# A change to a kernel

A Trainium2 kernel in Tile for eight cores. Each change is traced through the code before it is run; then its result is given, and at the end why.

## The inputs

From the reference program:

~~~python
D_MODEL = 1024
BATCH = 1
SEQ = 1024
DEPTH = 1
CHUNK = 64
HEAD_DIM = 64
RWKV_WIDTH = D_MODEL // 2
ATT_WIDTH = D_MODEL - RWKV_WIDTH
MIX_WIDTH = RWKV_WIDTH + ATT_WIDTH
RWKV_HEADS = RWKV_WIDTH // HEAD_DIM
ATT_HEADS = ATT_WIDTH // HEAD_DIM
KV_HEADS = 2
GROUP = ATT_HEADS // KV_HEADS
KV_WIDTH = KV_HEADS * HEAD_DIM
WINDOW = 128
WINDOW_CHUNKS = WINDOW // CHUNK
DECAY_LORA = 32
ICLR_LORA = 32
VALUE_LORA = 32
GATE_LORA = 96
D_FF = 2816
CONV_WIDTH = 3
N_ATT_COLS = ATT_WIDTH + 2 * KV_WIDTH
N_RWKV_COLS0 = 3 * RWKV_WIDTH + DECAY_LORA + ICLR_LORA + GATE_LORA
N_RWKV_COLS = N_RWKV_COLS0 + VALUE_LORA
N_IN0 = N_ATT_COLS + N_RWKV_COLS0
N_IN = N_ATT_COLS + N_RWKV_COLS
RMS_EPS = 1e-6
LNX_EPS = 64e-5
NEG_INF = -1e30
kernel_name = "hybrid_rwkv7_swa_sink_convffn_adaln"
~~~

The reference program's inputs, by name, type and shape, before any split over the cores:

~~~text
x: bfloat16 [1, 1024, 1024]
c: bfloat16 [1, 1024]
ada_w: bfloat16 [1, 1024, 6144]
ada_b: bfloat16 [1, 6144]
norm_mix_g: bfloat16 [1, 1024]
norm_ffn_g: bfloat16 [1, 1024]
w_in0: bfloat16 [1024, 2464]
w_in: bfloat16 [0, 1024, 2496]
shift_mu0: bfloat16 [1696]
shift_mu: bfloat16 [0, 1728]
rwkv_w0: bfloat16 [1, 512]
rwkv_w_up: bfloat16 [1, 32, 512]
rwkv_a0: bfloat16 [1, 512]
rwkv_a_up: bfloat16 [1, 32, 512]
rwkv_v0: bfloat16 [0, 512]
rwkv_v_up: bfloat16 [0, 32, 512]
rwkv_g_up: bfloat16 [1, 96, 512]
rwkv_k_k: bfloat16 [1, 512]
rwkv_k_a: bfloat16 [1, 512]
rwkv_r_k: bfloat16 [1, 8, 64]
rwkv_lnx_g: bfloat16 [1, 512]
rwkv_lnx_b: bfloat16 [1, 512]
attn_q_gain: bfloat16 [1, 64]
attn_k_gain: bfloat16 [1, 64]
attn_sinks: bfloat16 [1, 8]
w_out: bfloat16 [1, 1024, 1024]
ffn_w_up: bfloat16 [1, 1024, 5632]
ffn_conv_w: bfloat16 [1, 3, 5632]
ffn_conv_b: bfloat16 [1, 5632]
ffn_w_down: bfloat16 [1, 2816, 1024]
~~~

## The kernel

This version passes the check below. Parts that the changes do not touch are left out, as marked.

~~~python
import math
import ml_dtypes
import numpy as np
import concourse.bass as bass
import concourse.tile as tile
from concourse import mybir
from concourse.libnrt import logical_to_physical_core_id
from concourse.replica_groups import PhysicalAddress, get_dma_mask_from_physical
BF = mybir.dt.bfloat16
F32 = mybir.dt.float32
U8 = mybir.dt.uint8
ACT = mybir.ActivationFunctionType
OP = mybir.AluOpType
GROUPS = [list(range(8))]
E05 = math.exp(-0.5)
REF = 32.0 * E05
NEG = -1e30
def input_shard_spec():
    s = ("core_a", "core_b", "hbm")
    return {
        "x": (None, s, None),
        "ada_w": (None, None, s),
# ... lines 23 to 54 left out
def kernel(tc, ins, outs):
    nc = tc.nc
    V, A, G, T, SP = nc.vector, nc.scalar, nc.gpsimd, nc.tensor, nc.sync
# ... lines 58 to 66 left out
    with es:
# ... lines 68 to 70 left out
        def after(a, b, kind=mybir.DependencyClass.Sync):
            tc.add_manual_dep(a.ins, b.ins.name, mybir.DependencyInfo(kind, mybir.DependencyReason.DATA), reason="order")
        NOSYNC = mybir.DependencyClass.NoSync
        def bank(dt=F32):
            return ps.tile([128, 512 if dt == F32 else 1024], dt, name="b", tag="b")
        def abank(dt=F32):
            return ps.tile([128, 512 if dt == F32 else 1024], dt, name="a", tag="a", bufs=2)
        def cbank(dt=F32):
            return ps.tile([128, 512 if dt == F32 else 1024], dt, name="c", tag="c", bufs=1)
        def gbank(dt=F32):
            return ps.tile([128, 512 if dt == F32 else 1024], dt, name="g", tag="g", bufs=1)
        p1 = tc.sbuf_pool(name="p1", bufs=1)
        p1p = p1.__enter__()
        pe = tc.sbuf_pool(name="pe", bufs=1, side="right")
        pep = pe.__enter__()
        adaw = pep.tile([128, 8, 768], BF, name="adaw")
        wr = pep.tile([128, 8, 3, 64], BF, name="wr")
        xall = pep.tile([128, 4, 8, 256], BF, name="xall")
        xs = pep.tile([128, 1024], BF, name="xs")
        xsT = pep.tile([128, 8, 128], BF, name="xsT")
        junk = pep.tile([128, 1024], BF, name="junk")
        wl = pep.tile([128, 8, 160], BF, name="wl")
        hown = pep.tile([128, 8, 192], BF, name="hown")
        wa = pep.tile([128, 8, 768], BF, name="wa")
        hT = pep.tile([128, 8, 1088], BF, name="hT")
        xo = p1p.tile([128, 1024], BF, name="xo")
        SP.dma_start(out=xo[:], in_=x[0])
        A.preload_act_table_set("natural_log_exp_and_others")
        crow = p1p.tile([16, 128], BF, name="crow")
# ... lines 100 to 102 left out
        cons = keep.tile([128, 576], BF, name="cons")
        A.dma_start(out=cons[:], in_=cst_d[:])
        adab = p1p.tile([6, 128], BF, name="adab")
# ... lines 106 to 110 left out
        def load_wr(m):
            return SP.dma_start(out=wr[:, :, m, :], in_=wv[:, :, bass.ds(pid * 64 + (768 + 512 * m), 64)])
        load_wr(1)
        NR = 8
        prow = p1p.tile([NR, 128], BF, name="prow")
        V.memset(prow[:], 0.0)
        def dup(eng, row, ap, prow=prow):
            return eng.dma_start(out=prow[row:row + 1, :].rearrange("o (t c) -> o t c", t=2),
                          in_=ap.unsqueeze(0).unsqueeze(0).to_broadcast([1, 2, 64]))
        mu = ins["shift_mu0"]
        R_W0, R_A0, R_KK, R_MR, R_MK, R_MV, R_ML, R_MG = range(8)
        R_KA, R_RK, R_LG, R_LB, R_QG, R_KG = range(6)
        prow2 = p1p.tile([6, 128], BF, name="prow2")
# ... lines 124 to 126 left out
        G.dma_start(out=prow[R_MG:R_MG + 1, 0:96], in_=mu[1600:1696].unsqueeze(0))
        for r, src in ((R_KA, ins["rwkv_k_a"][0, :]), (R_RK, ins["rwkv_r_k"][0, 0, :]), (R_LG, ins["rwkv_lnx_g"][0, :]),
                       (R_LB, ins["rwkv_lnx_b"][0, :]), (R_QG, ins["attn_q_gain"][0, :]), (R_KG, ins["attn_k_gain"][0, :])):
            dup(SP, r, src, prow2)
        lup = p1p.tile([128, 2, 64], BF, name="lup")
# ... lines 132 to 142 left out
        ident32 = keep.tile([128, 128], F32, name="ident32")
        V.tensor_copy(out=ident32[:], in_=ident)
        refp = keep.tile([128, 5], F32, name="refp")
        for i, val in enumerate((REF, -REF, 64e-5, 1e-6, 1.0)):
            G.memset(refp[:, i:i + 1], val)
        wb = cbank()
        def warm(n, behind=None):
            for i in range(n):
                t = T.matmul(wb[:], ident, cons[:, 0:512], start=True, stop=True)
                if behind is not None and i == 0:
                    after(t, behind, NOSYNC)
            return t
        pb = abank(BF)
        T.transpose(pb[:, 0:16], crow[:], ident[0:16, 0:16])
        cT = keep.tile([128, 16], F32, name="cT")
        V.tensor_copy(out=cT[:], in_=pb[:, 0:16])
        cth = p1p.tile([128, 8], F32, name="cth")
        A.activation(out=cth[:], in_=cT[:, 0:8], func=ACT.Exp, scale=-1.0)
        V.tensor_scalar(out=cth[:], in0=cth[:], scalar1=1.0, scalar2=None, op0=OP.add)
        V.reciprocal(out=cth[:], in_=cth[:])
        csil = p1p.tile([128, 8], BF, name="csil")
        V.tensor_tensor(out=csil[:], in0=cth[:], in1=cT[:, 0:8], op=OP.mult)
        ss = p1p.tile([128, 1], F32, name="ss")
# ... lines 166 to 168 left out
        V.tensor_scalar(out=xs[:], in0=xo[:], scalar1=ss[:, 0:1], scalar2=None, op0=OP.mult)
# ... lines 170 to 172 left out
        V.tensor_copy(out=xsT[:], in_=pt[:].rearrange("p (k t) -> p k t", k=8))
        xoT = keep.tile([128, 8, 130], F32, name="xoT")
# ... lines 175 to 184 left out
        m6 = p1p.tile([128, 6], F32, name="m6")
        V.tensor_copy(out=m6[:], in_=pa[:, 0:6])
        pa2 = abank()
        w1_ = warm(7, T.transpose(pa2[0:6, 0:128], m6[:], ident32[:]))
        m6r = keep.tile([6, 128], F32, name="m6r")
# ... lines 190 to 192 left out
        prm = keep.tile([128, 32], F32, name="prm")
        V.tensor_copy(out=prm[:, 0:NR], in_=pp[:, 0:NR])
        def P(i):
            return prm[:, i:i + 1]
        V.tensor_scalar(out=prm[:, 16:21], in0=prm[:, R_MR:R_MG + 1], scalar1=-1.0, scalar2=1.0, op0=OP.mult, op1=OP.add)
        M1 = {R_MR: 16, R_MK: 17, R_MV: 18, R_ML: 19, R_MG: 20}
        V.tensor_scalar(out=prm[:, 21:23], in0=prm[:, R_W0:R_A0 + 1], scalar1=0.5, scalar2=None, op0=OP.mult)
        HW0, HA0 = P(21), P(22)
        mall = keep.tile([48, 128], F32, name="mall")
        with tc.collective(replica_groups=GROUPS, shared_outs=[mall[:], xall[:]], sems=5) as cc:
            def gather(q):
                return cc.remote_dma_broadcast_einops(xall[:, q], xsT[:, 2 * q:2 * q + 2, :].rearrange("p k t -> p (k t)"),
                                                      remote_sem=cc.sems[q], repeat="R p f -> S p R f")
# ... lines 206 to 215 left out
        mod = keep.tile([128, 48], F32, name="mod")
        modi = V.tensor_copy(out=mod[:], in_=pm[:, 0:48])
        SH1, SC1, G1, SH2, SC2, G2 = [mod[:, 8 * s:8 * s + 8] for s in range(6)]
        gs1 = keep.tile([128, 8], F32, name="gs1")
        V.scalar_tensor_tensor(out=gs1[:], in0=SC1, scalar=1.0, in1=cT[:, 8:16], op0=OP.add, op1=OP.mult)
# ... lines 221 to 231 left out
        msk = p1p.tile([128, 1024], U8, name="msk")
# ... lines 233 to 235 left out
        gup = p1p.tile([96, 64], BF, name="gup")
        late.append(SP.dma_start(out=gup[:], in_=ins["rwkv_g_up"][0]))
        amk = p1p.tile([128, 192], BF, name="amk")
        late.append(SP.dma_start(out=amk[:], in_=am_d[bass.ds(pid, 1), :, :].rearrange("o p c -> p (o c)")))
        snk = p1p.tile([128, 8], BF, name="snk")
        late.append(SP.dma_start(out=snk[:], in_=ins["attn_sinks"][0, :].partition_broadcast(128)))
        wout = wp.tile([128, 8, 1024], BF, name="wout")
        late.append(SP.dma_start(out=wout[:], in_=ins["w_out"][0].rearrange("(k p) n -> p k n", p=128)))
        flg = keep.tile([128, 1], F32, name="flg")
        late.append(SP.dma_start(out=flg[:], in_=fl_d[bass.ds(pid, 1), :, :].rearrange("o p c -> p (o c)")))
        cw = ins["ffn_conv_w"]
        frow = keep.tile([128, 2, 128], BF, name="frow")
# ... lines 248 to 252 left out
        g2row = keep.tile([8, 128], BF, name="g2row")
# ... lines 254 to 258 left out
        after(V.tensor_copy(out=lup[64:128], in_=lup[0:64]), htm[0], NOSYNC)
        rset = p1p.tile([128, 512], BF, name="rset")
        G.memset(rset[:], 1.0)
        G.memset(rset[:].rearrange("p (c t) -> p c t", c=8)[:, :, 0:1], 0.0)
        def proj(w_of_k, b, ks, behind=None):
            for k in ks:
                for h in range(2):
                    pl_ = T.matmul(b[64 * h:64 * h + 64, :], w_of_k(k), hT[:, k, 64 + 512 * h:576 + 512 * h],
                                   start=(k == 0), stop=(k == 7))
                    if behind:
                        after(pl_, behind, NOSYNC)
            return pl_
        blkr = (bank(), bank(), bank())
        wlkr = (wl[:, :, 0:64], wr[:, :, 1, :], wr[:, :, 0, :])
        for n, ks in ((0, (0, 1)), (1, (0, 1)), (0, (2, 3)), (1, (2, 3)), (0, (4, 5)), (0, (6, 7)), (1, (4, 5, 6, 7)), (2, range(5))):
            prl = proj(lambda k: wlkr[n][:, k, :], blkr[n], ks)
        vbank = cbank()
        last = [None]
        sti_ = []
        def shift(b, mi, dt=BF):
            st = p1p.tile([128, 514], BF, name=f"st{mi}", tag="st", bufs=2)
# ... lines 280 to 285 left out
            p = p1p.tile([128, 512], dt, name=f"p{mi}")
# ... lines 287 to 291 left out
        th = p1p.tile([128, 512], BF, name="th")
# ... lines 293 to 295 left out
        def lora(wi, src):
            b = abank()
            for h in (0, 64):
                lol = T.matmul(b[h:h + 64, :], lup[h:h + 64, wi, :], src[h:h + 64, :], start=True, stop=True)
                after(lol, prl, NOSYNC)
            return b, lol
# ... lines 302 to 304 left out
        kkr = p1p.tile([128, 512], BF, name="kkr")
        V.tensor_scalar(out=kkr[:], in0=pk[:], scalar1=P(R_KK), scalar2=None, op0=OP.mult)
        ksq = p1p.tile([128, 512], BF, name="ksq")
# ... lines 308 to 314 left out
        tw = p1p.tile([128, 512], F32, name="tw", tag="f0", bufs=1)
        twi = A.activation(out=tw[:], in_=pw[:], func=ACT.Tanh, scale=0.5, bias=HW0)
        V.tensor_scalar(out=tw[:], in0=tw[:], scalar1=-0.5 * E05, scalar2=-0.5 * E05, op0=OP.mult, op1=OP.add)
        ta = p1p.tile([128, 512], BF, name="ta")
        tai = A.activation(out=ta[:], in_=pal[:], func=ACT.Tanh, scale=0.5, bias=HA0)
        nega = p1p.tile([128, 512], BF, name="nega")
        after(sti_[-1], A.activation(out=nega[:], in_=ta[:], func=ACT.Copy, scale=-0.5, bias=-0.5), NOSYNC)
        ngi = G.tensor_tensor(out=nega[:], in0=nega[:], in1=kkr[:], op=OP.mult)
        cum = p1p.tile([128, 512], F32, name="cum", tag="f1", bufs=1)
        cumi = V.tensor_tensor_scan(out=cum[:], data0=rset[:], data1=tw[:], initial=0.0, op0=OP.mult, op1=OP.add)
        rn = p1p.tile([128, 8], F32, name="rn")
        rnb = p1p.tile([128, 8], BF, name="rnb")
        after(V.reciprocal(out=rn[:], in_=pn[:, 0:8]), cumi, NOSYNC)
# ... lines 328 to 331 left out
        prm2 = keep.tile([128, 16], F32, name="prm2")
        after(V.tensor_copy(out=prm2[:, 0:6], in_=pp2[:, 0:6]), rnbi, NOSYNC)
        def P2(i):
            return prm2[:, i:i + 1]
        V.tensor_scalar(out=prm2[:, 8:9], in0=P2(R_KA), scalar1=0.5, scalar2=None, op0=OP.mult)
        V.tensor_scalar(out=prm2[:, 9:10], in0=P2(R_KA), scalar1=-0.5, scalar2=1.0, op0=OP.mult, op1=OP.add)
        V.scalar_tensor_tensor(out=prm2[:, 10:11], in0=P2(R_QG), scalar=0.125, in1=P2(R_KG), op0=OP.mult, op1=OP.mult)
        HKA, FKA = P2(8), P2(9)
        rnp = bank()
# ... lines 341 to 343 left out
        Pt = p1p.tile([128, 8, 68], BF, name="Pt")
        G.memset(Pt[:, :, 3:4], math.exp(REF))
        cum8 = cum[:].rearrange("p (c t) -> p c t", c=8)
        Pc = p1p.tile([128, 8], F32, name="Pc")
        iP = p1p.tile([128, 512], BF, name="iP")
# ... lines 349 to 356 left out
        AR = p1p.tile([128, 2, 512], BF, name="AR")
        s8 = lambda t: t[:].rearrange("p (c t) -> p c t", c=8)
        bt = p1p.tile([128, 512], BF, name="bt")
        V.tensor_tensor(out=nega[:], in0=nega[:], in1=iP[:], op=OP.mult)
        V.tensor_tensor(out=AR[:, 0, :].rearrange("p (c t) -> p c t", c=8), in0=s8(kkr), in1=Pt[:, :, 3:67], op=OP.mult)
        V.tensor_tensor(out=bt[:], in0=rnp[:], in1=nega[:], op=OP.mult)
        V.tensor_tensor(out=AR[:, 1, :].rearrange("p (c t) -> p c t", c=8), in0=s8(pr), in1=Pt[:, :, 4:68], op=OP.mult)
        k2 = p1p.tile([128, 512], BF, name="k2")
        ta2 = p1p.tile([128, 512], BF, name="ta2")
        after(G.tensor_scalar(out=ta2[:], in0=ta[:], scalar1=HKA, scalar2=FKA, op0=OP.mult, op1=OP.add), ngi, NOSYNC)
        G.tensor_tensor(out=k2[:], in0=pk[:], in1=ta2[:], op=OP.mult)
        kt = p1p.tile([128, 512], BF, name="kt")
        kti = G.tensor_tensor(out=kt[:], in0=k2[:], in1=iP[:], op=OP.mult)
        rk = p1p.tile([128, 512], BF, name="rk")
        after(G.tensor_tensor(out=rk[:], in0=pr[:], in1=k2[:], op=OP.mult), kti, NOSYNC)
        G.tensor_scalar(out=rk[:], in0=rk[:], scalar1=P2(R_RK), scalar2=None, op0=OP.mult)
        V.tensor_copy(out=hown[:], in_=hT[:, :, bass.ds(pid * 128, 192)])
        bq = abank()
# ... lines 375 to 379 left out
        Q = [slice(0, 64), slice(64, 128)]
        GB = p1p.tile([128, 8, 2, 64], BF, name="GB")
        GK = p1p.tile([128, 8, 2, 64], BF, name="GK")
        M0 = p1p.tile([128, 8, 64], BF, name="M0")
# ... lines 384 to 391 left out
        mk14 = msk[:, 0:512].rearrange("p (c a t) -> p c a t", c=4, a=2)
        bm = [bank(), bank()]
        bs = [bank(), bank()]
        for h in range(2):
            for _, cl, e in hsubs(h):
                T.matmul(bm[h][Q[e], 64 * cl:64 * cl + 64], AR[Q[h], 0, tsl(cl, e)], bt[Q[h], tsl(cl, e)], start=True, stop=True)
            for _, cl, e in hsubs(h):
                matl = T.matmul(bs[h][Q[e], 128 * cl:128 * cl + 128], bt[Q[h], tsl(cl, e)], AR[Q[h], :, tsl(cl, e)],
                         start=True, stop=True)
            V.copy_predicated(out=M0[:, 4 * h:4 * h + 4, :], mask=mk2[:, 0:4, :],
                              data=bm[h][:, 0:256].rearrange("p (c t) -> p c t", c=4))
            gbi = V.copy_predicated(out=GB[:, 4 * h:4 * h + 4, 0, :], mask=mk14[:, :, 0, :],
                              data=bs[h][:].rearrange("p (c a t) -> p c a t", c=4, a=2)[:, :, 0, :])
        bkv = abank()
        for k in range(8):
            kvl_ = T.matmul(bkv[:, 0:192], wa[:, k, 512:640], hown[:, k, :], start=(k == 0), stop=(k == 7))
            after(kvl_, matl, NOSYNC)
        MR = p1p.tile([128, 8, 3, 64], BF, name="MR", tag="MR", bufs=2)
        pin = lambda a, b: (after(a, b, NOSYNC), a)[1]
        inv0 = V.tensor_tensor(out=MR[:, :, 2, :], in0=GB[:, :, 0, :], in1=i64.unsqueeze(1).to_broadcast([128, 8, 64]), op=OP.add)
        sql = []
        def square(h, m, mt, dst, both=True):
            b = bank()
            for _, cl, e in hsubs(h):
                c = 4 * h + cl
                q_ = T.matmul(b[Q[e], 128 * cl:128 * cl + 64], mt(Q[e], c), m(Q[e], c), start=True, stop=True)
                if both:
                    T.matmul(b[Q[e], 128 * cl + 64:128 * cl + 128], m(Q[e], c), mt(Q[e], c), start=True, stop=True)
            ev = A.copy if h == 0 else V.tensor_copy
            n_ = 2 if both else 1
            sql.append(q_)
            return ev(out=dst[:, 4 * h:4 * h + 4, 0:n_, :], in_=b[:].rearrange("p (c a t) -> p c a t", c=4, a=2)[:, :, 0:n_, :])
        mev = [square(h, lambda q, c: M0[q, c, :], lambda q, c: GB[q, c, 0, :], MR) for h in range(2)]
        pin(inv0, mev[1])
        after(V.scalar_tensor_tensor(out=pv[:], in0=pvb[:], scalar=P(M1[R_MV]), in1=pvs[:, 0:512], op0=OP.mult, op1=OP.add), gbi, NOSYNC)
        def incl(vb):
            for h in range(2):
                pin(V.copy_predicated(out=GB[:, 4 * h:4 * h + 4, 1, :], mask=mk14[:, :, 1, :],
                                  data=bs[h][:].rearrange("p (c a t) -> p c a t", c=4, a=2)[:, :, 1, :]), vb)
        TM = p1p.tile([128, 8, 3, 64], BF, name="TM")
        X = p1p.tile([128, 8, 128], BF, name="X")
        def time_major(h, pb_, ab):
            b = cbank(BF)
            for cl in range(4):
                t1 = slice(128 * cl, 128 * cl + 128)
                for n, src in enumerate((AR[Q[h], 0, t1], bt[Q[h], t1], kt[Q[h], t1], pv[Q[h], t1])):
                    o = 256 * cl + 64 * n
                    pin(T.transpose(b[:, o:o + 64], src, ident[Q[h], Q[h]]), pb_)
            src = b[:].rearrange("p (c n t) -> p c n t", c=4, n=4)
            pin(A.copy(out=X[:, 4 * h:4 * h + 4, 0:64], in_=src[:, :, 0, :]), ab)
            pin(A.copy(out=TM[:, 4 * h:4 * h + 4, :, :], in_=src[:, :, 1:4, :]), ab)
        qT = p1p.tile([128, 4, 128], BF, name="qT")
        A.copy(out=qT[:, 0:2], in_=bq[:, 0:256].rearrange("p (a t) -> p a t", a=2))
        asq = p1p.tile([128, 704], BF, name="asq")
        A.activation(out=asq[:, 0:256], in_=bq[:, 0:256], func=ACT.Square)
        A.activation(out=asq[:, 512:704], in_=bkv[:, 0:192], func=ACT.Square)
        bgo = gbank()
        for k in range(8):
            bgl_ = T.matmul(bgo[0:96, 0:129], wl[:, k, 64:160], hown[:, k, 63:192], start=(k == 0), stop=(k == 7))
            after(bgl_, sql[1], NOSYNC)
        gst = p1p.tile([96, 128], BF, name="gst")
        A.activation(out=gst[:], in_=bgo[0:96, 0:128], func=ACT.Copy, scale=prm[0:96, R_MG:R_MG + 1])
        gl = p1p.tile([96, 128], F32, name="gl")
        V.scalar_tensor_tensor(out=gl[:], in0=bgo[0:96, 1:129], scalar=prm[0:96, 20:21], in1=gst[:], op0=OP.mult, op1=OP.add)
        after(A.activation(out=gl[:], in_=gl[:], func=ACT.Exp, scale=-1.0), log_set, NOSYNC)
        A.activation(out=gl[:], in_=gl[:], func=ACT.Ln, bias=refp[0:96, 4:5])
        gso = p1p.tile([96, 128], BF, name="gso")
        A.activation(out=gso[:], in_=gl[:], func=ACT.Exp, scale=-1.0)
        gall = p1p.tile([96, 8, 128], BF, name="gall")
        with tc.collective(replica_groups=GROUPS, shared_outs=[gall[:]], sems=1) as cc:
            n_ = cc.remote_dma_broadcast_einops(gall[:], gso[:], remote_sem=cc.sems[0], repeat="R p f -> S p R f")
            cc.wait_inc(cc.sems[0], n_, acquire=[gall[:]])
        va = p1p.tile([96, 128], BF, name="va")
        vb = p1p.tile([96, 128], BF, name="vb")
        an = p1p.tile([128, 200], F32, name="an")
        def queries(pb_, ab):
            for a in range(2, 4):
                for k in range(8):
                    pin(T.matmul(bq[:, 128 * a:128 * a + 128], wa[:, k, 128 * a:128 * a + 128],
                                 hown[:, k, 64:192], start=(k == 0), stop=(k == 7)), pb_)
            pin(A.copy(out=qT[:, 2:4], in_=bq[:, 256:512].rearrange("p (a t) -> p a t", a=2)), ab)
            pin(A.activation(out=asq[:, 256:512], in_=bq[:, 256:512], func=ACT.Square), ab)
        def values(pb_, ab):
            b = cbank()
            for j, t_ in enumerate((va, vb)):
                for k in range(8):
                    pin(T.matmul(b[0:96, 128 * j:128 * j + 128], hown[:, k, 96 * j:96 * j + 96], wa[:, k, 640:768],
                                 start=(k == 0), stop=(k == 7)), pb_)
            pin(A.copy(out=va[:], in_=b[0:96, 0:128]), ab)
            pin(A.copy(out=vb[:], in_=b[0:96, 128:256]), ab)
        def norms(aa, pb_, ab):
            for a in aa:
                pin(T.matmul(bkv[:, 192 + 2 * a:194 + 2 * a], asq[:, 128 * a:128 * a + 128], oblk[:, ::64], start=True, stop=True), pb_)
            o = (0, 4) if aa[0] == 0 else (4, 8)
            if aa[0] == 0:
                pin(T.matmul(bkv[:, 200:392], oblk, asq[:, 512:704], start=True, stop=True), pb_)
                pin(A.activation(out=an[:, 8:200], in_=bkv[:, 200:392], func=ACT.Ln, scale=1.0 / 64, bias=refp[:, 3:4]), ab)
                A.activation(out=an[:, 8:200], in_=an[:, 8:200], func=ACT.Exp, scale=-0.5)
            pin(A.activation(out=an[:, o[0]:o[1]], in_=bkv[:, 192 + o[0]:192 + o[1]], func=ACT.Ln, scale=1.0 / 64, bias=refp[:, 3:4]), ab)
            A.activation(out=an[:, o[0]:o[1]], in_=an[:, o[0]:o[1]], func=ACT.Exp, scale=-0.5)
        def akv(pb_, ab):
            b = cbank()
            for h, cl, e in subs:
                c = 4 * h + cl
                pin(T.matmul(b[Q[e], 64 * c:64 * c + 64], GK[Q[e], c, 0, :], TM[Q[e], c, 2, :], start=True, stop=True), pb_)
            pin(A.copy(out=X[:, :, 64:128], in_=b[:].rearrange("p (c t) -> p c t", c=8)), ab)
        def mat1(dst, src, h, pb_, vb):
            b = cbank()
            for _, cl, e in hsubs(h):
                pin(T.matmul(b[Q[e], 128 * cl:128 * cl + 128], src[Q[h], tsl(cl, e)], AR[Q[h], :, tsl(cl, e)],
                             start=True, stop=True), pb_)
            pin(V.copy_predicated(out=dst[:, 4 * h:4 * h + 4, :, :].rearrange("p c a t -> p c (a t)"), mask=mk1,
                                  data=b[:].rearrange("p (c t) -> p c t", c=4)), vb)
        nsnk = p1p.tile([128, 8], F32, name="nsnk")
        pin(V.tensor_scalar(out=nsnk[:], in0=snk[:], scalar1=-1.0, scalar2=None, op0=OP.mult), inv0)
        mx = p1p.tile([128, 8], F32, name="mx")
        nmx = p1p.tile([128, 8], F32, name="nmx")
        den = p1p.tile([128, 8], F32, name="den")
        es_ = p1p.tile([128, 8], F32, name="es_")
        prb = p1p.tile([128, 8, 192], BF, name="prb")
        def score_mm(a, b_, pb_, get=None):
            s = slice(64 * b_, 64 * b_ + 64)
            b = (get or abank)()
            pin(T.matmul(b[:, 0:384].rearrange("p (i t) -> p i t", i=2), ident, amk[:].unsqueeze(1).to_broadcast([128, 2, 192]),
                         start=True, stop=False), pb_)
            for i in range(2):
                sl_ = T.matmul(b[:, 192 * i:192 * i + 192], qT[s, 2 * a + i, :], kT[s, a, :], start=False, stop=(i == 1))
            return b, sl_
        def scores(a, b_, b, vb):
            hs = slice(4 * a + b_, 4 * a + 4, 2)
            pin(V.tensor_reduce(out=mx[:, hs], in_=b[:, 0:384].rearrange("p (i t) -> p i t", i=2), axis=mybir.AxisListType.X, op=OP.max), vb)
            V.scalar_tensor_tensor(out=nmx[:, hs], in0=mx[:, hs], scalar=-1.0, in1=an[:, hs], op0=OP.mult, op1=OP.mult)
            V.tensor_tensor(out=nmx[:, hs], in0=nmx[:, hs], in1=nsnk[:, hs], op=OP.min)
            for i in range(2):
                g = 4 * a + 2 * i + b_
                A.activation(out=prb[:, g, :], in_=b[:, 192 * i:192 * i + 192], func=ACT.Exp, bias=nmx[:, g:g + 1],
                             scale=an[:, g:g + 1], accum_out=den[:, g:g + 1])
        def normalise(a, vb):
            h4 = slice(4 * a, 4 * a + 4)
            pin(V.tensor_tensor(out=es_[:, h4], in0=nmx[:, h4], in1=nsnk[:, h4], op=OP.subtract), vb)
            A.activation(out=es_[:, h4], in_=es_[:, h4], func=ACT.Exp)
            pin(V.tensor_tensor(out=den[:, h4], in0=den[:, h4], in1=es_[:, h4], op=OP.add), vb)
            V.reciprocal(out=den[:, h4], in_=den[:, h4])
            for g in range(4 * a, 4 * a + 4):
                n_ = V.tensor_scalar(out=prb[:, g, :], in0=prb[:, g, :], scalar1=den[:, g:g + 1], scalar2=None, op0=OP.mult)
            return n_
        kT = p1p.tile([128, 2, 192], BF, name="kT")
        def keys(b_, vb):
                pin(V.scalar_tensor_tensor(out=kT[Q[b_], b_, :], in0=bkv[Q[b_], 0:192], scalar=prm2[Q[b_], 10:11], in1=an[Q[b_], 8:200],
                                           op0=OP.mult, op1=OP.mult), vb)
                pin(V.tensor_copy(out=kT[Q[1 - b_], b_, :], in_=kT[Q[b_], b_, :]), vb)
        sb = []
        for n in range(1, 6):
            Mn = p1p.tile([128, 8, 3, 64], BF, name="MR", tag="MR", bufs=2)
            if n < 5:
                nev = [square(h, lambda q, c: MR[q, c, 0, :], lambda q, c: MR[q, c, 1, :], Mn, n < 4) for h in range(2)]
            bt_ = [gbank(), bank()]
            tev = []
            for h in range(2):
                for _, cl, e in hsubs(h):
                    c = 4 * h + cl
                    o = slice(64 * cl, 64 * cl + 64)
                    tl = T.matmul(bt_[h][Q[e], o], MR[Q[e], c, 0, :], MR[Q[e], c, 2, :], start=True, stop=(h == 1))
                    if h == 0:
                        tl = T.matmul(bt_[h][Q[e], o], i64[Q[e], :], MR[Q[e], c, 2, :], start=False, stop=True)
                src = bt_[h][:, 0:256].rearrange("p (c t) -> p c t", c=4)
                if h == 0:
                    tev.append(A.copy(out=Mn[:, 0:4, 2, :], in_=src))
                else:
                    tev.append(V.tensor_tensor(out=Mn[:, 4:8, 2, :], in0=src, in1=MR[:, 4:8, 2, :], op=OP.add))
            if n == 1:
                incl(mev[1])
                time_major(0, tl, nev[0])
            if n == 2:
                time_major(1, tl, nev[0])
                mat1(GK, kt, 0, tl, nev[1])
            if n == 3:
                mat1(GK, kt, 1, tl, nev[1])
                norms((0, 1), tl, nev[0])
                queries(tl, nev[0])
            if n == 4:
                akv(tl, nev[0])
                keys(0, nev[1])
                norms((2, 3), tl, tev[0])
            if n == 5:
                keys(1, tev[1])
                sb.append(score_mm(0, 0, tl)[0])
            MR, mev = Mn, nev
        Xc = p1p.tile([128, 8, 128], BF, name="Xc")
        for h in range(2):
            b = bank()
            for _, cl, e in hsubs(h):
                c = 4 * h + cl
                xcm = T.matmul(b[Q[e], 128 * cl:128 * cl + 128], MR[Q[e], c, 2, :], X[Q[e], c, :], start=True, stop=True)
            ev = A.copy if h == 0 else V.tensor_copy
            xci = ev(out=Xc[:, 4 * h:4 * h + 4, :], in_=b[:].rearrange("p (c t) -> p c t", c=4))
            if h == 0:
                xc0 = xci
        sb.append(score_mm(0, 1, xcm)[0])
        GT = p1p.tile([128, 8, 64], BF, name="GT")
        HZ = p1p.tile([128, 8, 2, 64], F32, name="HZ")
        V.memset(HZ[:, :, 0, :], 0.0)
        bs = [bank(), bank()]
        bh = [bank(), bank()]
        v4 = lambda b, lo: b[:, lo:lo + 256].rearrange("p (c t) -> p c t", c=4)
        for e in range(2):
            for h in range(2):
                T.matmul(bs[e][Q[h], 0:256].rearrange("p (c t) -> p c t", c=4), i64[Q[e], :],
                         i64[Q[e], :].unsqueeze(1).to_broadcast([64, 4, 64]), start=True, stop=False)
                for cl in range(4):
                    T.matmul(bs[e][Q[h], 64 * cl:64 * cl + 64], Xc[Q[e], 4 * h + cl, 0:64], TM[Q[e], 4 * h + cl, 0, :],
                             start=False, stop=(cl == 3))
            A.copy(out=GT[:, e::2, :], in_=v4(bs[e], 0))
        for e in range(2):
            for h in range(2):
                for cl in range(4):
                    c, o = 4 * h + cl, slice(64 * cl, 64 * cl + 64)
                    T.matmul(bh[e][Q[h], o], TM[Q[e], c, 0, :], Xc[Q[e], c, 64:128], start=True, stop=False)
                    hzl = T.matmul(bh[e][Q[h], o], TM[Q[e], c, 1, :], TM[Q[e], c, 2, :], start=False, stop=True)
            V.tensor_tensor(out=HZ[:, e::2, 1, :], in0=v4(bh[e], 0),
                            in1=Pc[:, e::2].unsqueeze(2).to_broadcast([128, 4, 64]), op=OP.mult)
        Z = p1p.tile([128, 8, 2, 64], BF, name="Z")
        for i in (0, 4):
            V.tensor_copy(out=Z[:, i, 0, :], in_=i64)
            V.memset(Z[:, i, 1, :], 0.0)
        ZE = p1p.tile([128, 2, 2, 64], BF, name="ZE")
        ET = p1p.tile([128, 64], BF, name="ET")
        SS = p1p.tile([128, 2, 64], BF, name="SS")
        QT = p1p.tile([128, 8, 64], BF, name="QT")
        y1 = p1p.tile([128, 512], F32, name="y1", tag="f0", bufs=1)
        W = p1p.tile([128, 512], BF, name="W")
        def step(i):
            b = bank()
            p = slice(0, 64) if i == 7 else slice(0, 128)
            for h in range(1 if i == 7 else 2):
                m_ = T.matmul(b[Q[h], 0:128], GT[Q[h], i, :], Z[Q[h], i, :, :], start=True, stop=True)
            v_ = V.scalar_tensor_tensor(out=ZE[p, i // 4, :, :] if i % 4 == 3 else Z[p, i + 1, :, :],
                                   in0=b[p, 0:128].rearrange("p (a t) -> p a t", a=2),
                                   scalar=Pc[p, i:i + 1], in1=HZ[p, i, :, :], op0=OP.mult, op1=OP.add)
            return m_, v_
        def qt(e):
            b = (cbank, bank)[e]()
            for h in range(2):
                for cl in range(4):
                    T.matmul(b[Q[h], 64 * cl:64 * cl + 64], Xc[Q[e], 4 * h + cl, 0:64], GB[Q[e], 4 * h + cl, 1, :],
                             start=True, stop=True)
            V.tensor_tensor(out=QT[:, e::2, :], in0=v4(b, 0),
                            in1=AR[:, 1, :].rearrange("p (c t) -> p c t", c=8)[:, e::2, :], op=OP.add)
            for h in range(2):
                for cl in range(4):
                    c, o = 4 * h + cl, slice(256 + 64 * cl, 320 + 64 * cl)
                    T.matmul(b[Q[h], o], Xc[Q[e], c, 64:128], GB[Q[e], c, 1, :], start=True, stop=False)
                    T.matmul(b[Q[h], o], TM[Q[e], c, 2, :], GK[Q[e], c, 1, :], start=False, stop=True)
            return A.copy(out=y1[:].rearrange("p (c t) -> p c t", c=8)[:, e::2, :], in_=v4(b, 256))
        for j in range(4):
            step(j)
            m_, v_ = step(4 + j)
            if j == 0:
                values(m_, v_)
            if j == 1:
                bb = cbank()
                pin(T.matmul(bb[:], oblk, rk[:], start=True, stop=True), m_)
                bon = p1p.tile([128, 512], BF, name="bon")
                pin(A.copy(out=bon[:], in_=bb[:]), v_)
                G.tensor_tensor(out=bon[:], in0=bon[:], in1=pv[:], op=OP.mult)
                G.tensor_scalar(out=bon[:], in0=bon[:], scalar1=P2(R_LB), scalar2=None, op0=OP.add)
            if j == 1:
                sb.append(score_mm(1, 0, m_, gbank)[0])
            if j == 2:
                qt(0)
            if j == 3:
                qt(1)
                sb.append(score_mm(1, 1, m_)[0])
            if j < 3:
                scores(j // 2, j % 2, sb[j], v_)
        normalise(0, v_)
        bw = cbank()
        for h, i in [(h, i) for i in range(8) for h in range(2) if 8 * h + i > 3]:
            bwl = T.matmul(bw[Q[h], 64 * i:64 * i + 64], Z[Q[h], i, 0, :], QT[Q[h], i, :], start=True, stop=True)
        b = bank(BF)
        T.transpose(b[Q[1], 0:64], ZE[Q[1], 0, 0, :], ident[Q[1], Q[1]])
        T.transpose(b[Q[0], 0:64], ZE[Q[0], 1, 0, :], ident[Q[0], Q[0]])
        V.tensor_copy(out=ET[:], in_=b[:, 0:64])
        b = bank()
        T.matmul(b[Q[0], 0:64], ET[Q[0], :], ZE[Q[0], 0, 1, :], start=True, stop=True)
        V.tensor_tensor(out=SS[Q[1], 0, :], in0=b[Q[0], 0:64], in1=ZE[Q[0], 1, 1, :], op=OP.add)
        A.copy(out=W[:, 256:512], in_=bw[:, 256:512])
        wl_ = A.copy(out=W[Q[1], 0:256], in_=bw[Q[1], 0:256])
        T.matmul(b[Q[1], 0:64], ET[Q[1], :], SS[Q[1], 0, :], start=True, stop=True)
        ssl = V.tensor_tensor(out=SS[Q[1], 1, :], in0=b[Q[1], 0:64], in1=ZE[Q[1], 0, 1, :], op=OP.add)
        scores(1, 1, sb[3], v_)
        prl_ = normalise(1, ssl)
        by = bank()
        yb = p1p.tile([128, 512], BF, name="yb")
        ysq = p1p.tile([128, 512], BF, name="ysq")
        rv = p1p.tile([128, 512], F32, name="rv", tag="f1", bufs=1)
        rvb = p1p.tile([128, 512], BF, name="rvb")
        HC = (slice(0, 256), slice(256, 512))
        for c in range(2):
            for h in range(2):
                for i in range(4 * c, 4 * c + 4):
                    o = slice(64 * i, 64 * i + 64)
                    T.matmul(by[Q[h], o], Z[Q[h], i, 1, :], QT[Q[h], i, :], start=True, stop=(h == 0 and c == 0))
                    if h == 0 and c:
                        byl = T.matmul(by[Q[0], o], ZE[Q[0], 0, 1, :], W[Q[0], o], start=False, stop=True)
                    elif h:
                        byl = T.matmul(by[Q[1], o], SS[Q[1], c, :], W[Q[1], o], start=False, stop=True)
        bg = cbank()
        for h in range(2):
            bgl = pin(T.matmul(bg[Q[h], :], gup[:], gall[:, 4 * h:4 * h + 4, :].rearrange("p r t -> p (r t)"), start=True, stop=True), byl)
        sg = p1p.tile([128, 512], BF, name="sg")
        pin(A.copy(out=sg[:], in_=bg[:]), wl_)
        G.tensor_tensor(out=bon[:], in0=bon[:], in1=sg[:], op=OP.mult)
        bcs, bvs = [bank(), bank()], [gbank(), bank()]
        for c in range(2):
            ybl = V.tensor_tensor(out=yb[:, HC[c]], in0=by[:, HC[c]], in1=y1[:, HC[c]], op=OP.add)
        bcls = []
        for c in range(2):
            bcl = T.matmul(bcs[c][:, 0:256], cmat, yb[:, HC[c]], start=True, stop=True)
            bcls.append(bcl)
            A.activation(out=ysq[:, HC[c]], in_=bcs[c][:, 0:256], func=ACT.Square, scale=0.125)
        for c in range(2):
            gnl = T.matmul(bvs[c][:, 0:256], oblk, ysq[:, HC[c]], start=True, stop=True)
            A.activation(out=rv[:, HC[c]], in_=bvs[c][:, 0:256], func=ACT.Ln, bias=refp[:, 2:3])
            A.activation(out=rvb[:, HC[c]], in_=rv[:, HC[c]], func=ACT.Exp, scale=-0.5)
        pab = p1p.tile([96, 2, 2, 4, 128], BF, name="pab")
        for q in range(2):
            b1 = abank(BF)
            for i in range(4):
                for kk_ in range(2):
                    t_ = T.transpose(b1[0:96, 512 * kk_ + 128 * i:512 * kk_ + 128 * i + 128], prb[:, 4 * q + i, 96 * kk_:96 * kk_ + 96], ident)
                    pin(t_, (bgl, bcls[0], bcls[1], gnl)[2 * q + (i > 1)])
            pin(V.tensor_copy(out=pab[:, q], in_=b1[0:96, :].rearrange("p (k i t) -> p k i t", k=2, i=4)), prl_)
        bo = abank()
        for i in range(8):
            kv, g = i // 4, i
            s = slice(64 * (i % 2), 64 * (i % 2) + 64)
            o = slice(128 * (i // 2), 128 * (i // 2) + 128)
            T.matmul(bo[s, o], va[:, 64 * kv:64 * kv + 64], pab[:, g // 4, 0, g % 4, :], start=True, stop=False)
            pvl = T.matmul(bo[s, o], vb[:, 64 * kv:64 * kv + 64], pab[:, g // 4, 1, g % 4, :], start=False, stop=True)
        wb = gbank()
        warm(3, pvl)
        oH = keep.tile([128, 12, 2], BF, name="oH")
        V.tensor_copy(out=oH[:, 0:4, :], in_=bo[:].rearrange("p (a t) -> p a t", a=4)[:, :, 126:128])
        oT = keep.tile([128, 4, 130], BF, name="oT")
        A.copy(out=oT[:, :, 2:130], in_=bo[:].rearrange("p (a t) -> p a t", a=4))
        z = p1p.tile([128, 512], BF, name="z")
        ysend = keep.tile([64, 8, 130], BF, name="ysend")
        V.memset(ysend[:, 0, 0:2], 0.0)
        for c in range(2):
            V.scalar_tensor_tensor(out=z[:, HC[c]], in0=bcs[c][:, 0:256], scalar=P2(R_LG), in1=sg[:, HC[c]], op0=OP.mult, op1=OP.mult)
        for c in range(2):
            V.tensor_tensor(out=z[:, HC[c]], in0=z[:, HC[c]], in1=rvb[:, HC[c]], op=OP.mult)
            for h in range(2):
                ysl = V.tensor_tensor(out=ysend[:, 4 * h + 2 * c:4 * h + 2 * c + 2, 2:130],
                                in0=z[Q[h], HC[c]].rearrange("p (c t) -> p c t", c=2),
                                in1=bon[Q[h], HC[c]].rearrange("p (c t) -> p c t", c=2), op=OP.add)
        V.tensor_copy(out=ysend[:, 1:8, 0:2], in_=ysend[:, 0:7, 128:130])
        pe.__exit__(None, None, None)
        w1 = es.enter_context(tc.sbuf_pool(name="w1", bufs=1, side="right", reuse_waits="tile"))
        NFT = 22
        NU1, ND1 = 8, 4
        wuv = ins["ffn_w_up"][0].rearrange("(k p) (g n) -> p k g n", p=128, g=2)
        wdv = ins["ffn_w_down"][0].rearrange("(f p) n -> p f n", p=128)
        wup, wdn = [], []
        def load_up(pool, behind=None):
            q = len(wup)
            t = pool.tile([128, 8, 2, 256], BF, name=f"wup{q}")
            for g in range(2):
                d = SP.dma_start(out=t[:, :, g, :], in_=wuv[:, :, g, 256 * q:256 * q + 256])
                if behind:
                    after(d, behind)
            wup.append(t)
        def load_dn(pool, behind=None):
            q = len(wdn)
            t = pool.tile([128, 2, 1024], BF, name=f"wdn{q}")
            d = SP.dma_start(out=t[:], in_=wdv[:, 2 * q:2 * q + 2, :])
            if behind:
                after(d, behind)
            wdn.append(t)
        for q in range(NU1 - 1):
            load_up(w1)
        G.tensor_copy(out=oH[:, 4:12, :], in_=xoT[:, :, 128:130])
        oall = keep.tile([128, 8, 24], BF, name="oall")
        with tc.collective(replica_groups=GROUPS, shared_outs=[oall[:]], sems=1) as cc:
            (s1,) = cc.sems
            n = cc.remote_dma_broadcast_einops(oall[:], oH[:].rearrange("p a t -> p (a t)"), remote_sem=s1,
                                               repeat="R p f -> S p R f")
            cc.wait_inc(s1, n, acquire=[oall[:]])
        prev_ = oall[:, bass.ds((pid + 7) % 8, 1), :].rearrange("p o (a t) -> p (o a) t", a=12)
        G.tensor_copy(out=oT[:, :, 0:2], in_=prev_[:, 0:4, :])
        G.tensor_copy(out=xoT[:, :, 0:2], in_=prev_[:, 4:12, :])
        pt = bank(BF)
        for i in range(2):
            T.transpose(pt[:, 128 * i:128 * i + 128], frow[:, i, :], ident)
        T.transpose(pt[:, 256:264], g2row[:], ident[0:8, 0:8])
        fpm = keep.tile([128, 264], F32, name="fpm")
        pin(V.tensor_copy(out=fpm[:], in_=pt[:, 0:264]), ysl)
        CB = lambda f: fpm[:, f:f + 1]
        CW = lambda j, f: fpm[:, (64, 128, 192)[j] + f:(64, 128, 192)[j] + f + 1]
        gs2 = keep.tile([128, 8], F32, name="gs2")
        V.scalar_tensor_tensor(out=gs2[:], in0=SC2, scalar=1.0, in1=fpm[:, 256:264], op0=OP.add, op1=OP.mult)
        yall = keep.tile([64, 8, 130], BF, name="yall")
        with tc.collective(replica_groups=GROUPS, shared_outs=[yall[:]], sems=1) as cc:
            (s2,) = cc.sems
            n = cc.remote_dma_broadcast_einops(yall[:], ysend[:], remote_sem=s2, rearrange="R p S f -> S p R f")
            cc.wait_inc(s2, n, acquire=[yall[:]])
        ob = [bank() for _ in range(4)]
        mixo = [ob[m // 2][:, 130 * (m % 2):130 * (m % 2) + 130] for m in range(8)]
        for m in range(8):
            for k in range(4):
                o_last = T.matmul(mixo[m], wout[:, 4 + k, 128 * m:128 * m + 128], oT[:, k, :], start=(m % 2 == 0 and k == 0), stop=False)
                if m % 2 == 0 and k == 0:
                    o_first = o_last
                after(o_last, gnl if o_first is o_last else o_first, NOSYNC)
        yT = keep.tile([128, 4, 130], BF, name="yT")
        yv = yall[:].rearrange("p (a b) f -> p b a f", b=2)
        yti = V.tensor_copy(out=yT[0:64], in_=yv[:, 0])
        V.tensor_copy(out=yT[64:128], in_=yv[:, 1])
        p1.__exit__(None, None, None)
        w2 = es.enter_context(tc.sbuf_pool(name="w2", bufs=1, reuse_waits="tile"))
        for what in "dddduddudduddud":
            if what == "u":
                load_up(w1 if len(wup) < NU1 else w2, yti)
            else:
                load_dn(w1 if len(wdn) < ND1 else w2, yti)
        p2 = es.enter_context(tc.sbuf_pool(name="p2", bufs=1, reuse_waits="tile"))
        xm = p2.tile([128, 8, 130], F32, name="xm")
        bms = abank()
        xqs = []
        for m in range(8):
            if m % 2 == 0:
                for j in range(m, m + 2):
                    for k in range(4):
# ... lines 826 to 829 left out
            xq = p2.tile([128, 130], BF, name=f"xq{m}")
            xql = A.activation(out=xq[:], in_=xm[:, m, :], func=ACT.Square)
            xqs.append(xq)
        for m in range(8):
            bml = pin(T.matmul(bms[:, 0:130], ones, xqs[m][:], start=(m == 0), stop=(m == 7)), yml)
        wb = cbank()
        warm(6, bml)
        rs = p2.tile([128, 130], F32, name="rs")
# ... lines 838 to 840 left out
        h2 = p2.tile([128, 8, 130], BF, name="h2")
        sh2f = keep.tile([128, 8], F32, name="sh2f")
        after(V.tensor_scalar(out=sh2f[:], in0=SH2, scalar1=flg[:, 0:1], scalar2=None, op0=OP.mult), yti, NOSYNC)
        xn2 = p2.tile([128, 8, 130], F32, name="xn2")
# ... lines 845 to 852 left out
        gT = p2.tile([128, NFT, 128], BF, name="gT")
        ring = [0]
        def ubank():
            ring[0] += 1
            return (bank, abank, bank, bank, abank, bank, gbank)[ring[0] % 7]()
        def up_mm(b, f, g, k):
            T.matmul(b[:, 0:130], wup[f // 2][:, k, g, 128 * (f % 2):128 * (f % 2) + 128], h2[:, k, :], start=(k == 0), stop=(k == 7))
        def up_act(bs, f):
            acc = []
            for g in range(2):
                b = bs[g]
                fi = 22 * g + f
                t = p2.tile([128, 128], F32, name=f"t{g}", tag=f"t{g}", bufs=3)
# ... lines 866 to 869 left out
            sl = p2.tile([128, 128], F32, name="sl", tag="sl", bufs=3)
            A.activation(out=sl[:], in_=acc[0][:], func=ACT.Silu)
            (V if f >= NFT - 2 else G).tensor_tensor(out=gT[:, f, :], in0=sl[:], in1=acc[1][:], op=OP.mult)
        def down_mm(o, m, f, t=slice(0, 128), first=True, last=True):
            return T.matmul(o, wdn[f // 2][:, f % 2, 128 * m:128 * m + 128], gT[:, f, t], start=(f == 0 and first), stop=(f == NFT - 1 and last))
        FIRST, LAG = 2, 5
        bd = cbank()
        bs = [[ubank(), ubank()] for _ in range(FIRST)]
        for k in range(8):
# ... lines 879 to 899 left out
        xf = p2.tile([128, 8, 128], BF, name="xf")
        pieces = []
        PIECES = ((0, 2, 0, 128), (2, 4, 0, 128), (4, 6, 0, 128), (6, 8, 0, 64), (6, 8, 64, 128))
        for lo_, hi, r0, r1 in PIECES:
# ... lines 904 to 906 left out
            for m in range(lo_, hi):
                if m < 4:
                    o = bd[:, 128 * m:128 * m + 128]
                else:
                    o = (abank, gbank)[m % 2]()[:, 0:r1 - r0]
                    for f in range(NFT):
                        d = down_mm(o, m, f, rows)
# ... lines 914 to 918 left out
            piece = p2.tile([r1 - r0, n_], BF, name=f"piece{lo_}_{r0}")
            A.copy(out=piece[:], in_=pt[0:r1 - r0, 0:n_])
            pieces.append(piece)
        whole = {lo_: p2.tile([128, 8, 128 * (hi - lo_)], BF, name=f"got{lo_}") for lo_, hi, r0, r1 in PIECES if r0 == 0}
        got = [whole[lo_][r0:r1] for lo_, hi, r0, r1 in PIECES]
        with tc.collective(replica_groups=GROUPS, shared_outs=[g[:] for g in whole.values()], sems=len(PIECES)) as cc:
            for arm in tc.SwitchCoreId([mybir.EngineType.Pool, mybir.EngineType.SP], n=128):
                rank = arm.logical % 8
# ... lines 927 to 936 left out
~~~

## The check

Each version is built for the chip and then run in the instruction-level simulator with its race detector on. The run must end, and the outputs must be finite and agree with the reference within bounds. A version can fail by a data race, a semaphore race, a deadlock, NaN or inf, wrong values, a read of memory that it has not written, or a refusal by the build. The simulator fills memory that was never written with NaN and refuses most reads of bytes that still belong to an earlier tile. Tile gives a tile its slot at its first write; tiles of one tag take their slots in the order in which the code first writes them, while other ready work may be reordered; a deadlock over slots is found when the kernel is built. The race detector takes semaphore waits and drains, with what follows from them, as order. Queue order serves between TensorE's matmuls and transposes, except in the row-tile case below; on another engine it does not order a compute instruction's write after an earlier compute instruction's read, whatever the distance. It also counts as data races, when nothing orders them, two engines on one PSUM bank and 32-partition quadrant, reads included; two matmuls from different row tiles of one tiling mode into one bank and quadrant; and two Pool instructions in which different Q7 cores both read or both write the same 16 partitions, the cores being counted from each operand's start partition. A wait on an engine's compute instruction covers its earlier compute instructions. Most reads of SBUF or PSUM bytes last written under another tensor's name are refused, padding included.

## Change 1, to the kernel above

~~~diff
--- before.py
+++ after.py
@@ -472,7 +472,7 @@
             pin(A.copy(out=qT[:, 2:4], in_=bq[:, 256:512].rearrange("p (a t) -> p a t", a=2)), ab)
             pin(A.activation(out=asq[:, 256:512], in_=bq[:, 256:512], func=ACT.Square), ab)
         def values(pb_, ab):
-            b = cbank()
+            b = gbank()
             for j, t_ in enumerate((va, vb)):
                 for k in range(8):
                     pin(T.matmul(b[0:96, 128 * j:128 * j + 128], hown[:, k, 96 * j:96 * j + 96], wa[:, k, 640:768],
@@ -588,6 +588,7 @@
             if h == 0:
                 xc0 = xci
         sb.append(score_mm(0, 1, xcm)[0])
+        scores(0, 0, sb[0], xci)
         GT = p1p.tile([128, 8, 64], BF, name="GT")
         HZ = p1p.tile([128, 8, 2, 64], F32, name="HZ")
         V.memset(HZ[:, :, 0, :], 0.0)
@@ -647,8 +648,6 @@
             step(j)
             m_, v_ = step(4 + j)
             if j == 0:
-                values(m_, v_)
-            if j == 1:
                 bb = cbank()
                 pin(T.matmul(bb[:], oblk, rk[:], start=True, stop=True), m_)
                 bon = p1p.tile([128, 512], BF, name="bon")
@@ -662,8 +661,8 @@
             if j == 3:
                 qt(1)
                 sb.append(score_mm(1, 1, m_)[0])
-            if j < 3:
-                scores(j // 2, j % 2, sb[j], v_)
+            if j in (0, 2):
+                scores(j // 2, 1 - j // 2, sb[j // 2 + 1], v_)
         normalise(0, v_)
         bw = cbank()
         for h, i in [(h, i) for i in range(8) for h in range(2) if 8 * h + i > 3]:
@@ -679,7 +678,8 @@
         wl_ = A.copy(out=W[Q[1], 0:256], in_=bw[Q[1], 0:256])
         T.matmul(b[Q[1], 0:64], ET[Q[1], :], SS[Q[1], 0, :], start=True, stop=True)
         ssl = V.tensor_tensor(out=SS[Q[1], 1, :], in0=b[Q[1], 0:64], in1=ZE[Q[1], 0, 1, :], op=OP.add)
-        scores(1, 1, sb[3], v_)
+        scores(1, 1, sb[3], ssl)
+        values(bwl, wl_)
         prl_ = normalise(1, ssl)
         by = bank()
         yb = p1p.tile([128, 512], BF, name="yb")
@@ -714,6 +714,9 @@
             gnl = T.matmul(bvs[c][:, 0:256], oblk, ysq[:, HC[c]], start=True, stop=True)
             A.activation(out=rv[:, HC[c]], in_=bvs[c][:, 0:256], func=ACT.Ln, bias=refp[:, 2:3])
             A.activation(out=rvb[:, HC[c]], in_=rv[:, HC[c]], func=ACT.Exp, scale=-0.5)
+        z = p1p.tile([128, 512], BF, name="z")
+        for c in range(2):
+            zl_ = V.scalar_tensor_tensor(out=z[:, HC[c]], in0=bcs[c][:, 0:256], scalar=P2(R_LG), in1=sg[:, HC[c]], op0=OP.mult, op1=OP.mult)
         pab = p1p.tile([96, 2, 2, 4, 128], BF, name="pab")
         for q in range(2):
             b1 = abank(BF)
@@ -721,7 +724,7 @@
                 for kk_ in range(2):
                     t_ = T.transpose(b1[0:96, 512 * kk_ + 128 * i:512 * kk_ + 128 * i + 128], prb[:, 4 * q + i, 96 * kk_:96 * kk_ + 96], ident)
                     pin(t_, (bgl, bcls[0], bcls[1], gnl)[2 * q + (i > 1)])
-            pin(V.tensor_copy(out=pab[:, q], in_=b1[0:96, :].rearrange("p (k i t) -> p k i t", k=2, i=4)), prl_)
+            pin(V.tensor_copy(out=pab[:, q], in_=b1[0:96, :].rearrange("p (k i t) -> p k i t", k=2, i=4)), (prl_, zl_)[q])
         bo = abank()
         for i in range(8):
             kv, g = i // 4, i
@@ -735,11 +738,8 @@
         V.tensor_copy(out=oH[:, 0:4, :], in_=bo[:].rearrange("p (a t) -> p a t", a=4)[:, :, 126:128])
         oT = keep.tile([128, 4, 130], BF, name="oT")
         A.copy(out=oT[:, :, 2:130], in_=bo[:].rearrange("p (a t) -> p a t", a=4))
-        z = p1p.tile([128, 512], BF, name="z")
         ysend = keep.tile([64, 8, 130], BF, name="ysend")
         V.memset(ysend[:, 0, 0:2], 0.0)
-        for c in range(2):
-            V.scalar_tensor_tensor(out=z[:, HC[c]], in0=bcs[c][:, 0:256], scalar=P2(R_LG), in1=sg[:, HC[c]], op0=OP.mult, op1=OP.mult)
         for c in range(2):
             V.tensor_tensor(out=z[:, HC[c]], in0=z[:, HC[c]], in1=rvb[:, HC[c]], op=OP.mult)
             for h in range(2):
~~~

### Trace

1. The diff, hunk by hunk.
- `values`: its PSUM tile `b` moves from tag "c" (`cbank`, bufs=1) to tag "g" (`gbank`, bufs=1).
- After the Xc block: a new call `scores(0, 0, sb[0], xci)`.
- Step loop, j == 0: `values(m_, v_)` goes; the `bb`/`bon` block comes from j == 1 to j == 0. The second `if j == 1` with `score_mm(1, 0, m_, gbank)` stays.
- Step loop, scores: only j in (0, 2), with `scores(j // 2, 1 - j // 2, sb[j // 2 + 1], v_)`.
- After `ssl`: `scores(1, 1, sb[3], ssl)`, formerly pinned to `v_`, then `values(bwl, wl_)`.
- `z` and its two `scalar_tensor_tensor` calls move ahead of `pab`, giving `zl_`.
- The `pab` copy for q = 1 is pinned to `zl_` instead of `prl_`.
- The old `z` tile and loop go.

2. Indices of the new score calls. `sb` fills as: n=5, (0,0) gives sb[0]; after Xc, (0,1) gives sb[1]; j=1, (1,0) gives sb[2]; j=3, (1,1) gives sb[3]. The new readers are (0,0) with sb[0]; j=0: `scores(0, 1, sb[1])`; j=2: `scores(1, 0, sb[2])`; after the loop (1,1) with sb[3]. Each pair (a, b_) matches its bank, and each sb entry exists in Python by then. Columns hs are {0,2}, {1,3}, {4,6}, {5,7}: all eight of `mx`, `nmx`, `den` and `prb` are written once, none twice.

3. Does the early `scores(0, 0, ...)` read anything not yet written? It reads `an[:, 0:4:2]`, written in `norms((0, 1), tl, nev[0])` at n=3; `nsnk`, written before the rounds; and sb[0], from `score_mm(0, 0, tl)` at n=5, which used `kT[0:64, 0, :]` from `keys(0, nev[1])` at n=4 and `qT[:, 0:2]`. `prb`, `den`, `mx`, `nmx` are declared before the rounds. `xci` after the h loop is the h=1 value, `V.tensor_copy`, so the pin joins two VectorE instructions. Nothing is read early.

4. Tag "a", two slots. First writes in order: bq, bkv, sb[0], sb[1], sb[3], b1 (q=0), b1 (q=1), bo. sb[0] follows bq, whose last readers are in `queries` at n=3. sb[1] follows bkv, last read by `keys(1, tev[1])` and `norms((2, 3), ...)`. sb[3] at j=3 needs sb[0] free: its readers are now even earlier in the code. b1 (q=0) needs sb[1], read at j=0. b1 (q=1) needs sb[3], read by `scores(1, 1, sb[3], ssl)`. bo needs the q=0 `pab` copy. Could the later pin to `ssl` close a ring? `ssl` comes from `ET`, `ZE` and a tag "b" bank; none of these needs an "a" slot after sb[3]. No ring.

5. Tag "g", one slot. The order is now bgo, five `bt_[0]`, sb[2] at j=1, the `values` tile, bvs[0], the `wb` of `warm(3, pvl)`. The `values` matmuls wait for sb[2]'s readers, `scores(1, 0, sb[2], v_)` at j=2, which is earlier in the code. Could sb[2] be waiting on something behind `values`? Its readers need `an[:, 4:8]` (n=4), `nsnk` and VectorE's j=2 step; none needs va or vb. bvs[0] then waits for the two copies `pin(A.copy(out=va[:], ...), ab)` and the vb one, pinned to `wl_`. `wl_` reads `bw`, written through `bwl`, which needs only Z, QT and the "c" slot. The chain runs one way.

6. Tag "c", one slot. With `values` gone the order is akv, bb, qt(0), bw, bg. bb at j=0 needs akv's `A.copy` into X, which Xc already needed. The j=0 copy of bb is pinned to that trip's `v_`, and qt(0) comes at j=2. bw waits for qt(0)'s readers, the QT add and the y1 copy; bg waits for `W`'s copies. A suspicion that qt(0) might now come before bb fails on the code order: j=0 precedes j=2.

7. The `bon` block one trip earlier. It reads `rk` and `pv`, both written before the squaring rounds, and `P2(R_LB)`, in `prm2[:, 0:6]`. GpSimd touches only `bon`, `pv`, `prm2`, all in SBUF, on 128 partitions; bb is read by ScalarE. Each core keeps its own 16 partitions, so no cross-core Pool pair arises. The `sg` product still follows.

8. The late `values`. It reads `hown` and `wa`, in pool `pe`, which exits after the `ysend` lines, still later; the w1 loads that reuse the room wait per tile. Writers of va and vb now sit shortly before the readers `T.matmul(bo[s, o], va[...], ...)`, still after them in code, so a tracked read after write holds. The output is b[0:96], one 2 KiB bank: columns 0:128 for j=0 and 128:256 for j=1. Does the second group's start clear the first's bits? The Trainium skill's PSUM page says a first matmul clears bits, not data, over the bank and quadrants written; the groups are issued one after another, so the first group is complete and keeps its values. A rearrangement that interleaved the two groups would break that, but both are emitted consecutively into one bank of one tile, where two TensorE instructions get queue order, and their order is not altered by the tag.

9. Bank sharing between engines at the reuse of g. sb[2]'s row-64 matmuls and the 128-row `values` matmuls share a slot, but VectorE's and ScalarE's reads of sb[2] come between; those reads wait for the score matmuls and `values` waits for the reads. The same holds from `values` to bvs[0] through the ScalarE copies. No unordered pair remains on the bank.

10. `z` moved. It reads `bcs[c][:, 0:256]` (PSUM), `P2(R_LG)` and `sg`, all produced above in the code; one tensor input from PSUM, so it is legal for VectorE. ScalarE's Square reads the same banks: the Trainium skill's PSUM page counts reads against reads as collisions, but both name one tile, and same-bank accesses by two engines to one tile are ordered by the dependency tracking. The later in-place `z * rvb` and the `ysend` adds still follow. `z` is the same 1 KiB per partition in the same pool, so space does not grow.

11. The pin of `pab` q=1 to `zl_`. Is there a ring? `zl_` needs `bcs[1]` (matmul `bcls[1]`) and `sg`. The q=1 transposes are pinned to `bcls[1]` and `gnl`; `gnl` needs `ysq`. None needs `pab`. Is the lost pin to `prl_` needed for data? The transposes read `prb[:, 4:8]`, which normalise(1) writes, so a data dependency on `prb` remains; the pin was only order. It closes.

12. normalise(0, v_) now comes with den[0:4] complete from (0,0) and (0,1), and normalise(1, ssl) after (1,1). The `den` columns 5 and 7 that `accum_out` writes are disjoint from 0:4. New names in use, `bwl`, `wl_`, `zl_`, `HC`, `sg`, `bcs`, are all bound before use, and every new pin joins instructions of one engine (bwl TensorE, wl_ ScalarE, xci, ssl, zl_ VectorE).

13. Weighing. No fault was found: arithmetic is unchanged, each score bank has its one reader set, and slot chains run forward. The riskiest new access is the `values` tile in the single "g" slot between sb[2] and bvs[0]; it is closed by `scores(1, 0, ...)` at j=2 coming before it and by the copies pinned to `wl_` coming before bvs[0]. The change touches none of the left-out lines (shift, up_act and others). The forecast is a pass.

Verdict before the run: it passes the check (chance of passing: 90 in 100).

### Result

The version passed the check.

## Why change 1 passed

A near version read memory that it had not written, or went out of bounds:

~~~text
concourse.bass_interp.WorkerFailure: Worker process crashed during simulation: 1 (exit code 1), 2 (exit code 1), 3 (exit code 1), 4 (exit code 1), 5 (exit code 1), 6 (exit code 1), 7 (exit code 1), 8 (exit code 1)
Worker 1 raised RuntimeError: Attempt to read data for sbuf tensor nmx_642 (id: 89) accessed memory that's partially uninitialized
(The other workers' errors are in this exception's `raised`, and on stderr.)
~~~

From that version to this one:

~~~diff
--- before.py
+++ after.py
@@ -663,5 +663,5 @@
                 sb.append(score_mm(1, 1, m_)[0])
             if j in (0, 2):
-                scores((j + 1) // 2, (j + 1) % 2, sb[j // 2 + 1], v_)
+                scores(j // 2, 1 - j // 2, sb[j // 2 + 1], v_)
         normalise(0, v_)
         bw = cbank()
~~~

The easiest break was the score schedule: four calls must cover all eight columns of `nmx`, `den` and `prb`, each with the bank holding its head pair. `hs = slice(4 * a + b_, 4 * a + 4, 2)` gives {0,2}, {1,3}, {4,6}, {5,7} for (0,0), (0,1), (1,0), (1,1). `score_mm` fills `sb` in that order. The loop's `scores(j // 2, 1 - j // 2, sb[j // 2 + 1], v_)` gives (0,1) with sb[1] at j=0 and (1,0) with sb[2] at j=2. The calls outside it supply (0,0) with sb[0] and (1,1) with sb[3]. So `normalise(1, ssl)` finds `nmx[:, 4:8]` whole.

The near version had `(j + 1) // 2, (j + 1) % 2`: still (0,1) at j=0, but (1,1) at j=2. Columns {5,7} were then written twice, and {4,6} never. The message says a read of `nmx_642` met memory that is partially uninitialized. It names no instruction; the reader is likely `in0=nmx[:, h4]` in `normalise(1, ssl)`, the printed read that spans columns 4 to 7.

The deciding rule, that most reads of never-written bytes are refused, comes from the check's text and the message; the column count comes from the code.

On a chip. No chip run of this version is shown, and a pass in the simulator leaves that open.

The trace in hindsight. Step 2 decided it: it ran the index formula for both trips, matched each pair to its `sb` entry and counted all eight columns once. Recounted, its four sets are right, and one of them, {4,6}, is exactly what the near version lost. Step 13 ranked the tag "g" slot as riskiest. The pass settles, for the checker only, the slot doubts in steps 4 to 6, the late `values` in step 8 and the moved `z` in step 10. What the left-out lines do cannot be checked from the printed code; the score schedule in step 2 does not rest on them.

To carry over. When calls that each fill a strided share of a tile are rescheduled by a new index formula, evaluate it for every trip, and check that the shares cover what the later whole-slice read takes, each from its own source bank.
